# Two-layer modulated transformer trunk with dilated and latent attention plus MLP

A Trainium2 kernel in Tile, and a series of changes to it. Each change is traced through the code, then its result is given.

The kernel runs two layers, each with four pairs of dilated heads, four pairs of latent heads, an output projection and a squared-ReLU MLP, over 512 tokens kept transposed in `xT`. Weights arrive by SP DMAs, mostly into `raw` tiles; `split` cuts them into a high part on ScalarE and a low part on GpSimd, and `mm3` adds three TensorE products into a PSUM bank. Layer 0 opens with a `tc.manual_schedule` block that fixes the code order of SP, DVE, Activation and Pool while modulation rows, the first norm and the first projections run. After it, `weave` emits the preparation of one head pair between the steps of another, and `run` interleaves the first preparations of layer 1. Tracked data dependencies and slot releases order most of the rest, and `tc.keep_in_program_order` pins single instructions.

## The inputs

The reference program's inputs, by name, type and shape:

~~~text
x: float32 [1, 512, 1024]
c: float32 [1, 1024]
positions: int32 [1, 512]
w_mod: float32 [2, 1024, 6144]
b_mod: float32 [2, 6144]
g_norm_mix: float32 [2, 1024]
w_in: float32 [2, 1024, 1952]
g_q_dil: float32 [2, 64]
g_k_dil: float32 [2, 64]
g_cq: float32 [2, 256]
w_q_up: float32 [2, 256, 768]
g_ckv: float32 [2, 128]
w_kv_up: float32 [2, 128, 1024]
g_q_nope: float32 [2, 64]
g_q_rope: float32 [2, 32]
g_k_nope: float32 [2, 64]
g_k_rope: float32 [2, 32]
w_out: float32 [2, 1024, 1024]
g_norm_mlp: float32 [2, 1024]
w_mlp_in: float32 [2, 1024, 4096]
w_mlp_out: float32 [2, 4096, 1024]
~~~

## The kernel

This version passes the check below.

~~~python
import math
from contextlib import ExitStack
import numpy as np
import concourse.bass as bass
import concourse.tile as tile
from concourse import mybir
from concourse._compat import with_exitstack
F32 = mybir.dt.float32
F32R = mybir.dt.float32r
I32 = mybir.dt.int32
AF = mybir.ActivationFunctionType
OP = mybir.AluOpType
AX = mybir.AxisListType
L = 2
D = 1024
S = 512
H = 8
EPS = 1e-6
NQ, NR = 64, 32
W_C = 416
CFGS = ((128, 1), (512, 4), (2048, 16))
SLOPES = [2.0 ** (-8.0 * (h + 1) / H) for h in range(H)]
C_BMOD, C_GMIX, C_GMLP, C_GQD, C_GKD, C_GCQ, C_GCKV, C_GQN, C_GKN, N_COL = 0, 48, 56, 64, 65, 66, 68, 69, 70, 71
NRM = (('AAGG', 'GAGA'), ('GAGA', 'GAVG'))
TUNE = dict(
    F0=(0, 0), F1=(6.4, 2.33), T0=(3.23, 2.08), T1=(8.8, 8.8), M0=(0, 0), M1=(4, 4), M2=(4.1, 4.1),
    M3=(6.5, 6.55), LD0=(5, 5), LD1=(9, 9), LM=(6.45, 7.11), LO=(7.2, 7.2), OD0=(3.1, 3.1), OD1=(5.1, 5.1),
    OL0=(3.5, 3.5), OL1=(10.04, 10.04), MV0=(1.5,), MV1=(3.75,), MV2=(5.37,), MV3=(8,), MV4=(0.62,),
    MV5=(6.55,), MP0=(3.45,), MP1=(8.6,), W0=(13.54,), W1=(29.5,), W2=(33,),
)
@with_exitstack
def trunk(ctx: ExitStack, tc: tile.TileContext, a):
    nc = tc.nc
    tn = lambda k: TUNE[k][min(lay[0], len(TUNE[k]) - 1)]
    lay = [0]
    V, A, G, T, SY = nc.vector, nc.scalar, nc.gpsimd, nc.tensor, nc.sync
    const = ctx.enter_context(tc.tile_pool(name="const", bufs=1))
    pool = ctx.enter_context(tc.tile_pool(name="pool", bufs=1))
    psum = ctx.enter_context(tc.tile_pool(name="psum", bufs=1, space=bass.MemoryType.PSUM))
    dram = ctx.enter_context(tc.tile_pool(name="dram", bufs=1, space=bass.MemoryType.DRAM))
    uid = [0]
    def nm(p):
        uid[0] += 1
        return f"{p}{uid[0]}"
    BUFS = dict(h=8, qk=8, ot=8, pt=4, zz=2, raw=3, wh=4, wl=4, P=3, b=2, s=2, o=1, st=9, hs=9,
                mm=4, sc=2, tr=2)
    def t4(tag, shape, dt=F32R):
        return pool.tile(list(shape), dt, tag=tag, bufs=BUFS[tag], name=nm(tag))
    def s2(shape=(128, 512), dt=F32, tag="s"):
        return pool.tile(list(shape), dt, tag=tag, bufs=BUFS[tag], name=nm(tag))
    def small(n, tag="st"):
        return pool.tile([128, n], F32, tag=tag, bufs=BUFS[tag], name=nm(tag))
    def ps(tag, shape=(128, 512)):
        return psum.tile(list(shape), F32, tag=tag, bufs=BUFS[tag], name=nm(tag))
    def f(ap):
        return ap.bitcast(F32)
    def rot(i):
        return const.tile([128, 4, 2, 16], F32, tag=f"rot{i}", name=nm("rot"))
    def col(n, name):
        return const.tile([128, n], F32, name=nm(name))
    posc = const.tile([128, 4], I32, name="posc")
    inv = col(16, "inv")
    posr = s2([128, S], I32)
    A.dma_start(posc, a["pos"].rearrange("(t p) -> p t", p=128))
    A.dma_start(inv, bass.AP(tensor=a["inv"].tensor, offset=a["inv"].offset, ap=[[0, 128], [1, 16]]))
    A.dma_start(posr, bass.AP(tensor=a["pos"].tensor, offset=a["pos"].offset, ap=[[0, 128], [1, S]]))
    cs = col(8, "cs")
    SY.dma_start(cs, a["c"].rearrange("(k p) -> p k", p=128))
    ident = const.tile([128, 128], F32, name="ident")
    SY.dma_start(ident, a["ident"])
    xT = [const.tile([128, S], F32, name=f"x{j}") for j in range(8)]
    for j in range(8):
        SY.dma_start(xT[j], a["xT"][j])
    cols = [col(N_COL, f"cols{l}") for l in range(L)]
    SY.dma_start(cols[0], a["cols"][0])
    ones = const.tile([128, 128], F32, name="ones")
    V.memset(ones, 1.0)
    epsc = col(1, "eps")
    V.memset(epsc, EPS)
    def exp_tables():
        pre = A.preload_act_table_set("natural_log_exp_and_others")
        tc.keep_in_program_order(pre)
        ctx.enter_context(tc.issue_after(pre.ins))
    exp_tables()
    e = small(8)
    A.activation(e, cs, AF.Exp, scale=-1.0)
    V.tensor_scalar(e, e, 1.0, None, op0=OP.add)
    V.reciprocal(e, e)
    V.tensor_tensor(cs, cs, e, op=OP.mult)
    cb = const.tile([128, D], F32, name="cb")
    cbp = [ps("tr") for _ in range(2)]
    for i in range(2):
        dg = s2([128, 4, 128], tag="P")
        for k in range(4):
            V.tensor_scalar(dg[:, k], ident, cs[:, 4 * i + k:4 * i + k + 1], None, op0=OP.mult)
        T.matmul(cbp[i], ones, dg.rearrange("p k c -> p (k c)"), start=True, stop=True)
    sines = const.tile([128, 2, 4, 16], F32, name="sines")
    sin, cos = sines[:, 0], sines[:, 1]
    pf = col(4, "pf")
    def rotary():
        G.tensor_copy(pf, posc)
        ang, kf, w_ = sin, cos, s2([128, 4, 16])
        for t in range(4):
            G.tensor_scalar(ang[:, t], inv, pf[:, t:t + 1], 0.0, op0=OP.mult, op1=OP.add)
        G.tensor_scalar(kf, ang, 1.0 / (2 * math.pi), 12582912.0, op0=OP.mult, op1=OP.add)
        G.tensor_scalar(kf, kf, -12582912.0, 0.0, op0=OP.add, op1=OP.add)
        c1 = 6.28125
        c2 = float(np.float32(np.round((2 * math.pi - c1) * 2.0 ** 20) / 2.0 ** 20))
        c3 = 2 * math.pi - c1 - c2
        for cc in (c1, c2, c3):
            G.tensor_scalar(w_, kf, -cc, 0.0, op0=OP.mult, op1=OP.add)
            G.tensor_tensor(ang, ang, w_, op=OP.add)
        PI_ = 3.1415925
        G.tensor_scalar(ang, ang, PI_, -PI_, op0=OP.min, op1=OP.max)
        A.activation(kf, ang, AF.Abs)
        G.tensor_scalar(kf, kf, -1.0, math.pi / 2, op0=OP.mult, op1=OP.add)
    modc = [col(48, f"mod{l}") for l in range(L)]
    amix = [col(8, f"am{l}") for l in range(L)]
    amlp = [col(8, f"al{l}") for l in range(L)]
    def mod_load(l, i, tag):
        w = t4(tag, [128, D], F32)
        SY.dma_start(w, a["wmod"][l, i])
        return w
    def mod_block(l, i, tag="raw", pool_=False, pin=False):
        out = modc[l][:, i:i + 1]
        w = mod_load(l, i, tag)
        if pool_:
            G.tensor_tensor(w, w, cb, op=OP.mult)
            A.activation(w, w, AF.Copy, accum_out=out)
        else:
            r = V.scalar_tensor_tensor(w, w, 1.0, cb, op0=OP.mult, op1=OP.mult, accum_out=out)
            if pin:
                tc.keep_in_program_order(r)
    def mod_gate(l, second):
        i = 24 * second + 16
        V.tensor_tensor(modc[l][:, i:i + 8], modc[l][:, i:i + 8], cols[l][:, C_BMOD + i:C_BMOD + i + 8], op=OP.add)
    def mod_norm(l, second):
        b0 = 24 * second
        for i in (b0, b0 + 8):
            V.tensor_tensor(modc[l][:, i:i + 8], modc[l][:, i:i + 8], cols[l][:, C_BMOD + i:C_BMOD + i + 8], op=OP.add)
        g0 = C_GMLP if second else C_GMIX
        V.scalar_tensor_tensor((amlp if second else amix)[l], modc[l][:, b0 + 8:b0 + 16], 1.0,
                               cols[l][:, g0:g0 + 8], op0=OP.add, op1=OP.mult)
    gb0 = col(8, "gb0")
    V.scalar_tensor_tensor(gb0, cols[0][:, C_BMOD + 8:C_BMOD + 16], 1.0, cols[0][:, C_GMIX:C_GMIX + 8], op0=OP.add, op1=OP.mult)
    mraw = const.tile([128, 2, 16], F32, name="mraw")
    def first_norm(j):
        am, sh, t = amix[0][:, j:j + 1], modc[0][:, j:j + 1], small(2)
        gain = cols[0][:, C_GMIX + j:C_GMIX + j + 1]
        A.activation(t[:, 0:1], mraw[:, 0, 8 + j:9 + j], AF.Identity, bias=gb0[:, j:j + 1], scale=gain)
        A.activation(t[:, 1:2], mraw[:, 0, j:j + 1], AF.Identity, bias=cols[0][:, C_BMOD + j:C_BMOD + j + 1])
        A.activation(am, mraw[:, 1, 8 + j:9 + j], AF.Identity, bias=t[:, 0:1], scale=gain)
        A.activation(sh, mraw[:, 1, j:j + 1], AF.Identity, bias=t[:, 1:2])
    modq = []
    def queue_mod(l, second, gate):
        b0 = 24 * second + (16 if gate else 0)
        n = 8 if gate else 16
        for i in range(n):
            def fn(i=i, **kw):
                mod_block(l, b0 + i, **kw)
                if i == n - 1:
                    mod_gate(l, second) if gate else mod_norm(l, second)
            modq.append(fn)
    for l, second, gate in ((0, 0, 1), (0, 1, 0), (0, 1, 1), (1, 0, 0), (1, 0, 1), (1, 1, 0), (1, 1, 1)):
        queue_mod(l, second, gate)
    def next_mod(**kw):
        if modq:
            modq.pop(0)(**kw)
    def rsqrt_tiny(v, n, bank):
        y, t, r = bank[:, 512 - n:512], small(n), small(n)
        A.activation(t, v, AF.Ln, bias=epsc)
        A.activation(y, t, AF.Exp, scale=-0.5)
        V.scalar_tensor_tensor(t, v, EPS, y, op0=OP.add, op1=OP.mult)
        V.scalar_tensor_tensor(t, t, -0.5, y, op0=OP.mult, op1=OP.mult)
        V.scalar_tensor_tensor(r, t, 1.5, y, op0=OP.add, op1=OP.mult)
        return r
    def split(raw, n, tags=("wh", "wl"), keep=False):
        hi, lo = t4(tags[0], [128, 1024])[:, :n], t4(tags[1], [128, 1024])[:, :n]
        ra = A.activation(hi, raw, AF.Copy)
        rg = G.tensor_tensor(lo, raw, f(hi), op=OP.subtract)
        if keep:
            tc.keep_in_program_order(ra)
            tc.keep_in_program_order(rg)
        return hi, lo
    def load(src, n, raw="raw", keep=False):
        raw = t4(raw, [128, 1024], F32)[:, :n]
        r = SY.dma_start(raw, src)
        if keep:
            tc.keep_in_program_order(r)
        return raw
    def load_split(src, n, keep=False, tags=("wh", "wl")):
        return split(load(src, n, keep=keep), n, tags, keep=keep)
    def mm3(out, sh, sl, mh, ml, first, last):
        T.matmul(out, sh, mh, start=first, stop=False)
        T.matmul(out, sl, mh, start=False, stop=False)
        T.matmul(out, sh, ml, start=False, stop=last)
    HALF = [slice(0, 256), slice(256, 512)]
    def inv_rms(p, v, t):
        A.activation(t, p, AF.Ln, bias=epsc, scale=1.0 / D)
        V.tensor_scalar(v, p, 1.0 / D, EPS, op0=OP.mult, op1=OP.add)
        A.activation(p, t, AF.Exp, scale=-0.5)
        V.tensor_tensor(t, v, p, op=OP.mult)
        V.scalar_tensor_tensor(t, t, -0.5, p, op0=OP.mult, op1=OP.mult)
        V.scalar_tensor_tensor(p, t, 1.5, p, op0=OP.add, op1=OP.mult)
    def square_sum(acc, hf):
        part = ps("sc")[:, :256]
        A.activation(part, xT[0][:, hf], AF.Square)
        for j in range(1, 8):
            sq = s2([128, 256])
            A.activation(sq, xT[j][:, hf], AF.Square)
            V.tensor_tensor(acc if j == 7 else part, part, sq, op=OP.add)
    def norm_chunk(j, hf, y, A_, b_, hh, hl, on_pool):
        n = hf.stop - hf.start
        u = s2([128, n], tag="b") if on_pool else ps("sc")[:, :n]
        hi, lo = hh[j // 2][:, j % 2, hf], hl[j // 2][:, j % 2, hf]
        ga, be = A_[:, j:j + 1], b_[:, j:j + 1]
        if on_pool:
            V.tensor_tensor(u, xT[j][:, hf], y, op=OP.mult)
            A.activation(hi, u, AF.Identity, bias=be, scale=ga)
            G.tensor_scalar(u, u, ga, be, op0=OP.mult, op1=OP.add)
            G.tensor_tensor(lo, u, f(hi), op=OP.subtract)
        else:
            V.scalar_tensor_tensor(u, xT[j][:, hf], ga, y, op0=OP.mult, op1=OP.mult)
            A.activation(hi, u, AF.Identity, bias=be)
            V.scalar_tensor_tensor(lo, u, be, f(hi), op0=OP.add, op1=OP.subtract)
    def norm(hf, A_, b_, hh, hl):
        w = s2([128, 2, 256], tag="P")
        acc, v = s2([128, 256], tag="P"), w[:, 0]
        t = w[:, 1]
        square_sum(acc, hf)
        p = ps("tr")
        y, y0 = p[:, 0:256], p[:, 256:512]
        T.matmul(y, ones, acc, start=True, stop=True)
        V.tensor_scalar(v, y, 1.0 / D, EPS, op0=OP.mult, op1=OP.add)
        A.activation(t, v, AF.Ln)
        A.activation(y0, t, AF.Exp, scale=-0.5)
        V.tensor_tensor(t, v, y0, op=OP.mult)
        V.scalar_tensor_tensor(t, t, -0.5, y0, op0=OP.mult, op1=OP.mult)
        V.scalar_tensor_tensor(y, t, 1.5, y0, op0=OP.add, op1=OP.mult)
        for j in range(8):
            norm_chunk(j, hf, y, A_, b_, hh, hl, j % 2)
    def new_h():
        hh, hl = [], []
        for i in range(4):
            hh.append(t4("h", [128, 2, S]))
            hl.append(t4("h", [128, 2, S]))
        return hh, hl
    bias_d = [dram.tile([4, 128, S], F32, name=f"bias{h}") for h in range(8)]
    def positions():
        part = []
        for src, n, tile_ in ((posr, S, lambda dt: t4("ot", [128, 2, S], dt)),
                              (posc, 4, lambda dt: const.tile([128, 2, 4], dt, name=nm("pc")))):
            it = tile_(I32)
            V.tensor_scalar(it[:, 0], src, 16, None, op0=OP.arith_shift_right)
            V.tensor_scalar(it[:, 1], src, 65535, None, op0=OP.bitwise_and)
            ft = it.bitcast(F32) if n == S else tile_(F32)
            V.tensor_copy(ft, it)
            part.append(ft)
        row, clm = part
        V.tensor_scalar(clm[:, 0], clm[:, 0], -65536.0, None, op0=OP.mult)
        V.tensor_scalar(clm[:, 1], clm[:, 1], -1.0, None, op0=OP.mult)
        return row, clm
    def distances(row, clm):
        dist = [t4("ot", [128, 2, S], F32) for _ in range(2)]
        for qb in range(4):
            d, t = dist[qb // 2][:, qb % 2], s2()
            tc.keep_in_program_order(G.tensor_scalar(d, row[:, 0], 65536.0, clm[:, 0, qb:qb + 1], op0=OP.mult, op1=OP.add))
            G.tensor_scalar(t, row[:, 1], 1.0, clm[:, 1, qb:qb + 1], op0=OP.mult, op1=OP.add)
            G.tensor_tensor(d, d, t, op=OP.add)
        return dist
    def head(l, h, hd, score, bias, vals, o):
        pt = [(t4("pt", [128, 4, 256]), t4("pt", [128, 4, 256])) for _ in range(2)]
        for qb in range(4):
            sc = ps("sc")
            score(hd, sc, qb)
            m, l_, r_ = (small(1, "hs") for _ in range(3))
            P = s2(tag="P")
            if bias:
                b = s2(tag="b")
                if l == 0:
                    dist, g = bias
                    A.activation(b, dist[qb // 2][:, qb % 2], AF.Abs, scale=SLOPES[h])
                    G.tensor_tensor(b, b, g[:, 384 - 128 * qb:896 - 128 * qb], op=OP.add)
                    SY.dma_start(bias_d[h][qb], b)
                else:
                    SY.dma_start(b, bias_d[h][qb])
                V.tensor_tensor_reduce(P, sc, b, op0=OP.add, op1=OP.min, scale=1.0, scalar=3e38, accum_out=m)
                A.activation(P, P, AF.Exp, bias=m, scale=-1.0, accum_out=l_)
            else:
                V.tensor_reduce(m, sc, axis=AX.X, op=OP.max, negate=True)
                A.activation(P, sc, AF.Exp, bias=m, scale=1.0, accum_out=l_)
            V.reciprocal(r_, l_)
            e_ = NRM[l][bool(bias)][qb]
            if e_ == "A":
                A.activation(P, P, AF.Copy, scale=r_)
            elif e_ == "V":
                V.tensor_scalar(P, P, r_, None, op0=OP.mult)
            else:
                G.tensor_scalar(P, P, r_, 0.0, op0=OP.mult, op1=OP.add)
            tr = ps("tr", (128, 4, 128))
            for kc in range(4):
                T.transpose(tr[:, kc], P[:, kc * 128:(kc + 1) * 128], ident)
            c0 = (qb % 2) * 128
            hi, lo = (t[:, :, c0:c0 + 128] for t in pt[qb // 2])
            A.activation(hi, tr, AF.Copy)
            V.tensor_tensor(lo, tr, f(hi), op=OP.subtract)
            yield
        po = ps("tr")
        for qh in range(2):
            for kc in range(4):
                for w in range(2):
                    T.matmul(po[:, HALF[qh]], vals(hd, kc), pt[qh][w][:, kc], start=(kc == 0 and w == 0), stop=(kc == 3 and w == 1))
        r = slice(64 * hd, 64 * hd + 64)
        A.activation(o[r], po[64:128], AF.Copy)
        V.tensor_tensor(o[r], po[0:64], o[r], op=OP.add)
        yield
    hh, hl = new_h()
    bias0 = None
    for l in range(L):
        cl = cols[l]
        lay[0] = l
        def hx(t, k, c0, c1):
            return t[k // 2][:, k % 2, c0:c1]
        OT = []
        sm = (NQ + NR) ** -0.5
        kcol, mcol = col(1, "kcol"), col(1, "mcol")
        def gains():
            V.tensor_tensor(kcol, cl[:, C_GQD:C_GQD + 1], cl[:, C_GKD:C_GKD + 1], op=OP.mult)
            V.tensor_scalar(kcol, kcol, -(64.0 ** -0.5), None, op0=OP.mult)
            V.memset(mcol, sm)
            V.tensor_tensor(mcol[:64], cl[:64, C_GQN:C_GQN + 1], cl[:64, C_GKN:C_GKN + 1], op=OP.mult)
            V.tensor_scalar(mcol[:64], mcol[:64], sm, None, op0=OP.mult)
        def group(src, n):
            ws = {}
            def put(i, hi, lo):
                ws[i] = (hi.rearrange("p (k n) -> p k n", k=2), lo.rearrange("p (k n) -> p k n", k=2))
            def load(i, keep=False, tags=("wh", "wl")):
                put(i, *load_split(src[i], 2 * n, keep, tags))
            def step(bank, k, tb):
                mm3(bank, hx(hh, k, tb * 128, tb * 128 + 128), hx(hl, k, tb * 128, tb * 128 + 128),
                    ws[k // 2][0][:, k % 2], ws[k // 2][1][:, k % 2], k == 0, k == 7)
            return [lambda i=i, **kw: load(i, **kw) for i in range(4)], step, put
        def blocks(w, n, step, chain, tags=("mm",) * 4):
            for tb in range(4):
                st = {}
                def mm(k, tb=tb, st=st):
                    if k == 0:
                        st["b"] = ps(tags[tb])
                    step(st["b"][:, :n], k, tb)
                w["mm"].append([lambda k=k, mm=mm: mm(k) for k in range(8)])
                w["chain"].append(lambda tb=tb, st=st: chain(tb, st["b"]))
        def dil_prep(pr, k_outer=False):
            w = dict(mm=[], chain=[])
            w["load"], step, w["put"] = group(a["win"][l, pr], 384)
            R = {}
            def chain(tb, bank):
                half, t = tb // 2, tb % 2
                if tb == 0:
                    R["QS"], R["KH"], R["KL"] = (t4("qk", [128, 2, S]) for _ in range(3))
                    R["VD"] = t4("qk", [128, 4, 2, 2, 64])
                if t == 0:
                    R[half] = t4("pt" if pr == 0 else "zz", [128, 2, 4, 2, 64], F32)
                nb = 2 if l == 0 else 1
                if t == 0 or nb == 1:
                    R["sq"], R["bank"] = s2([128, 4 * nb, 64]), []
                sq, got = R["sq"], R["bank"]
                got.append((t, bank))
                A.activation(sq[:, 4 * len(got) - 4:4 * len(got)].rearrange("p h d -> p (h d)"), bank[:, 0:256],
                             AF.Square, scale=1.0 / 8)
                def values():
                    src = bank[:, 256:384].rearrange("p (h d) -> p h d", h=2)
                    vt = R["VD"][:, tb]
                    A.activation(vt[:, :, 0], src, AF.Copy)
                    V.tensor_tensor(vt[:, :, 1], src, f(vt[:, :, 0]), op=OP.subtract)
                if nb == 2:
                    values()
                if len(got) == nb:
                    v = small(4 * nb)
                    V.tensor_reduce(v, sq, axis=AX.X, op=OP.add)
                    rs = rsqrt_tiny(v, 4 * nb, bank)
                    for u, (t_, bk) in enumerate(got):
                        src = bk[:, 0:256].rearrange("p (h o d) -> p h o d", h=4, o=1).to_broadcast([128, 4, 2, 64])
                        scl = rs[:, 4 * u:4 * u + 4].rearrange("p (h o d) -> p h o d", o=1, d=1).to_broadcast([128, 4, 2, 64])
                        V.tensor_tensor(R[half][:, t_], src, scl, op=OP.mult)
                if nb == 1:
                    values()
            def tail(half):
                dq = R[half]
                for is_k in range(2):
                    tr = ps("mm", (128, 2, 2, 128))
                    for hd in range(2):
                        for t in range(2):
                            T.transpose(tr[:, hd, t], dq[:, t, 2 * is_k + hd].rearrange("p a b -> p (a b)"), ident)
                    src = tr.rearrange("p h t c -> p h (t c)")
                    if is_k:
                        kh, kl = R["KH"][:, :, HALF[half]], R["KL"][:, :, HALF[half]]
                        A.activation(kh, src, AF.Copy, scale=kcol)
                        V.scalar_tensor_tensor(kl, src, kcol, f(kh), op0=OP.mult, op1=OP.subtract)
                    else:
                        q = R["QS"][:, :, HALF[half]]
                        A.activation(q, src, AF.Copy)
                        V.tensor_tensor(q[64:128], src[64:128], f(q[64:128]), op=OP.subtract)
            def score(hd, sc, qb):
                q = R["QS"][:, hd, qb * 128:(qb + 1) * 128]
                T.matmul(sc, q, R["KH"][:, hd], start=True, stop=False)
                T.matmul(sc, q, R["KL"][:, hd], start=False, stop=True)
            w["score"], w["vals"] = score, lambda hd, kc: R["VD"][:, kc, hd].rearrange("p a b -> p (a b)")
            w["tail"] = [lambda half=half: tail(half) for half in range(2)]
            if k_outer:
                w["step"], w["do_chain"] = step, chain
            else:
                blocks(w, 384, step, chain, ("mm", "mm", "sc", "sc") if pr == 0 else ("mm",) * 4)
            return w
        def rope_tables(src, is_k):
            g = const.tile([128, NR], F32, tag="gr", name=nm("gr"))
            SY.dma_start(g, bass.AP(tensor=src.tensor, offset=src.offset, ap=[[0, 128], [1, NR]]))
            C = rot(2 * is_k)
            Sn = rot(2 * is_k + 1)
            ga = g[:, 0:16].rearrange("p (o d) -> p o d", o=1).to_broadcast([128, 4, 16])
            gb = g[:, 16:32].rearrange("p (o d) -> p o d", o=1).to_broadcast([128, 4, 16])
            tc.keep_in_program_order(G.tensor_tensor(C[:, :, 0], cos, ga, op=OP.mult))
            tc.keep_in_program_order(G.tensor_tensor(C[:, :, 1], cos, gb, op=OP.mult))
            tc.keep_in_program_order(G.tensor_tensor(Sn[:, :, 0], sin, gb, op=OP.mult))
            G.tensor_scalar(Sn[:, :, 0], Sn[:, :, 0], -1.0, 0.0, op0=OP.mult, op1=OP.add)
            tc.keep_in_program_order(G.tensor_tensor(Sn[:, :, 1], sin, ga, op=OP.mult))
            return C, Sn
        lat = {}
        def latent():
            w = dict(mm=[], chain=[])
            w["load"], step, w["put"] = group(a["winc"][l], W_C)
            def chain(tb, bank):
                if tb == 0:
                    lat["kr"] = const.tile([128, 4, NR], F32, tag="kr", name=nm("kr"))
                    lat["cn"] = [t4("zz", [128, 2, 384], F32) for _ in range(2)]
                kr, cn = lat["kr"], lat["cn"][tb // 2][:, tb % 2]
                sq = s2()
                v = small(3)
                for i, (c0, c1_) in enumerate(((0, 256), (256, 384), (384, 416))):
                    A.activation(sq[:, c0:c1_], bank[:, c0:c1_], AF.Square, scale=(c1_ - c0) ** -0.5, accum_out=v[:, i:i + 1])
                rs = rsqrt_tiny(v, 3, bank)
                V.tensor_scalar(cn[:, 0:256], bank[:, 0:256], rs[:, 0:1], None, op0=OP.mult)
                V.tensor_scalar(cn[:, 256:384], bank[:, 256:384], rs[:, 1:2], None, op0=OP.mult)
                V.tensor_scalar(kr[:, tb], bank[:, 384:416], rs[:, 2:3], None, op0=OP.mult)
            blocks(w, W_C, step, chain)
            w["step"], w["do_chain"] = step, chain
            def tail():
                cn = lat["cn"]
                lat["CT"] = []
                for i in range(3):
                    tr = ps("mm", (128, 4, 128))
                    for tb in range(4):
                        T.transpose(tr[:, tb], cn[tb // 2][:, tb % 2, i * 128:(i + 1) * 128], ident)
                    ct = t4("ot", [128, 2, S])
                    src = tr.rearrange("p t c -> p (t c)")
                    g = cl[:, C_GCQ + i:C_GCQ + i + 1]
                    A.activation(ct[:, 0], src, AF.Copy, scale=g)
                    V.scalar_tensor_tensor(ct[:, 1], src, g, f(ct[:, 0]), op0=OP.mult, op1=OP.subtract)
                    lat["CT"].append(ct)
            def rope():
                lat["Cq"], lat["Sq"] = rope_tables(a["gqr"][l], 0)
                Ck, Sk = rope_tables(a["gkr"][l], 1)
                krot = lat["krot"] = rot(4)
                kv_ = lat["kr"].rearrange("p t (a d) -> p t a d", a=2)
                t1 = s2([128, 4, 2, 16])
                G.tensor_tensor(krot, kv_, Ck, op=OP.mult)
                G.tensor_tensor(t1[:, :, 0], kv_[:, :, 1], Sk[:, :, 0], op=OP.mult)
                G.tensor_tensor(t1[:, :, 1], kv_[:, :, 0], Sk[:, :, 1], op=OP.mult)
                G.tensor_tensor(krot, krot, t1, op=OP.add)
            w["tail"], w["rope"] = tail, rope
            return w
        def mla_prep(pr):
            R = {}
            def load():
                R["w"] = load_split(a["wup"][l, pr], 640)
            def mm(tb):
                CT, (wh, wl) = lat["CT"], R["w"]
                tk = slice(tb * 128, tb * 128 + 128)
                bk = R[tb] = ps("mm")
                mm3(bk[:, 0:256], CT[2][:, 0, tk], CT[2][:, 1, tk], wh[:, 384:640], wl[:, 384:640], True, True)
                for k in range(2):
                    mm3(bk[:, 256:448], CT[k][:, 0, tk], CT[k][:, 1, tk], wh[:, k * 192:(k + 1) * 192],
                        wl[:, k * 192:(k + 1) * 192], k == 0, k == 1)
            def chain(tb):
                Cq, Sq, krot = lat["Cq"], lat["Sq"], lat["krot"]
                half, t = tb // 2, tb % 2
                if tb == 0:
                    R["QH"], R["QL"], R["MH"], R["ML"] = (t4(("h", "qk")[pr % 2], [128, 2, S]) for _ in range(4))
                    R["VM"] = t4("qk", [128, 4, 2, 2, 64])
                bk = R[tb]
                if t == 0:
                    R["sq"] = s2([128, 2, 4, 64])
                    R["sr"] = const.tile([128, 2, 2, 32], F32, tag="sr", name=nm("sr"))
                    R["n", half] = t4("zz", [128, 2, 4, 96], F32)
                sq, sr = R["sq"], R["sr"]
                A.activation(sq[:, t].rearrange("p h d -> p (h d)"), bk[:, 128:384], AF.Square, scale=NQ ** -0.5)
                A.activation(sr[:, t].rearrange("p h d -> p (h d)"), bk[:, 384:448], AF.Square, scale=NR ** -0.5)
                src = bk[:, 0:128].rearrange("p (h d) -> p h d", h=2)
                vt = R["VM"][:, tb]
                A.activation(vt[:, :, 0], src, AF.Copy)
                V.tensor_tensor(vt[:, :, 1], src, f(vt[:, :, 0]), op=OP.subtract)
                if t == 0:
                    return
                v = small(12)
                V.tensor_reduce(v[:, 0:8], sq.rearrange("p t h d -> p (t h) d"), axis=AX.X, op=OP.add)
                V.tensor_reduce(v[:, 8:12], sr.rearrange("p t h d -> p (t h) d"), axis=AX.X, op=OP.add)
                rs = rsqrt_tiny(v, 12, bk)
                n9 = R["n", half]
                xr = s2([128, 2, 2, 2, 32])
                for u in range(2):
                    bu = R[tb - 1 + u]
                    V.tensor_tensor(xr[:, 0, u], bu[:, 384:448].rearrange("p (h d) -> p h d", h=2),
                                    rs[:, 8 + 2 * u:10 + 2 * u].rearrange("p (h o) -> p h o", o=1).to_broadcast([128, 2, 32]), op=OP.mult)
                    V.tensor_tensor(n9[:, u, :, 0:64], bu[:, 128:384].rearrange("p (h d) -> p h d", h=4),
                                    rs[:, 4 * u:4 * u + 4].rearrange("p (h o) -> p h o", o=1).to_broadcast([128, 4, 64]), op=OP.mult)
                x0 = xr[:, 0].rearrange("p t h (a d) -> p t h a d", a=2)
                x1 = xr[:, 1].rearrange("p t h (a d) -> p t h a d", a=2)
                two = slice(tb - 1, tb + 1)
                def tb4(t_):
                    return t_.rearrange("p t (o d) -> p t o d", o=1).to_broadcast([128, 2, 2, 16])
                for i in range(2):
                    G.tensor_tensor(x1[:, :, :, i], x0[:, :, :, 1 - i], tb4(Sq[:, two, i]), op=OP.mult)
                for i in range(2):
                    G.tensor_tensor(x0[:, :, :, i], x0[:, :, :, i], tb4(Cq[:, two, i]), op=OP.mult)
                G.tensor_tensor(n9[:, :, 2:4, 64:96], xr[:, 0], xr[:, 1], op=OP.add)
                G.tensor_copy(n9[:, :, 0:2, 64:96],
                              krot[:, two].rearrange("p t (o a) d -> p t o (a d)", o=1).to_broadcast([128, 2, 2, 32]))
            def tail(half):
                n96 = R["n", half]
                for is_k in range(2):
                    tr = ps("mm", (128, 2, 2, 128))
                    for hd in range(2):
                        for t in range(2):
                            T.transpose(tr[:96, hd, t], n96[:, t, (0 if is_k else 2) + hd], ident)
                    src = tr.rearrange("p h t c -> p h (t c)")[:96]
                    dh, dl = (R["MH"], R["ML"]) if is_k else (R["QH"], R["QL"])
                    dh, dl = dh[:96, :, HALF[half]], dl[:96, :, HALF[half]]
                    if is_k:
                        A.activation(dh, src, AF.Copy, scale=mcol[:96])
                        V.scalar_tensor_tensor(dl, src, mcol[:96], f(dh), op0=OP.mult, op1=OP.subtract)
                    else:
                        A.activation(dh, src, AF.Copy)
                        V.tensor_tensor(dl, src, f(dh), op=OP.subtract)
            def score(hd, sc, qb):
                qs = slice(qb * 128, (qb + 1) * 128)
                mm3(sc, R["QH"][:96, hd, qs], R["QL"][:96, hd, qs], R["MH"][:96, hd], R["ML"][:96, hd], True, True)
            return dict(load=[load], mm=[[lambda tb=tb: mm(tb)] for tb in range(4)],
                        chain=[lambda tb=tb: chain(tb) for tb in range(4)], tail=[lambda h=h: tail(h) for h in range(2)],
                        score=score, vals=lambda hd, kc: R["VM"][:, kc, hd].rearrange("p a b -> p (a b)"))
        def heads(st, w):
            pr, bias = st % 4, (bias0 if l == 0 else True) if st < 4 else None
            o = s2(tag="o")
            for hd in range(2):
                yield from head(l, 2 * pr + hd, hd, w["score"], bias, w["vals"], o)
            ot = t4("h" if st in (2, 3) else "ot", [128, 2, S])
            A.activation(ot[:, 0], o, AF.Copy)
            G.tensor_tensor(ot[:, 1], o, f(ot[:, 0]), op=OP.subtract)
            OT.append(ot)
        gt1 = modc[l][:, 16:24]
        def add_x(j, hf, p, gt):
            V.scalar_tensor_tensor(xT[j][:, hf], p, gt[:, j:j + 1], xT[j][:, hf], op0=OP.mult, op1=OP.add)
        wo = {}
        def out_load(half, jj):
            hi, lo = load_split(a["wout"][l, half, jj], 1024, tags=("zz", "zz") if half and jj == 3 else ("wh", "wl"))
            wo[half, jj] = (hi.rearrange("p (j k m) -> p j k m", j=2, k=4), lo.rearrange("p (j k m) -> p j k m", j=2, k=4))
        def out_dil(j):
            wh, wl = wo[0, j // 2]
            p = ps("mm")
            for k in range(4):
                mm3(p, wh[:, j % 2, k], wl[:, j % 2, k], OT[k][:, 0], OT[k][:, 1], k == 0, k == 3)
            add_x(j, slice(0, S), p, gt1)
        def run(events):
            for _, fn in sorted(events, key=lambda x: x[0]):
                fn()
        def weave(main, events):
            ev = sorted(events, key=lambda x: x[0])
            i = 0
            for _ in main:
                i += 1
                while ev and ev[0][0] < i:
                    ev.pop(0)[1]()
            for _, fn in ev:
                fn()
        def spread(fns, p0, p1):
            return [(p0 + (p1 - p0) * i / max(1, len(fns) - 1), fn) for i, fn in enumerate(fns)]
        def flow(w, p0, p1):
            d = (p1 - p0) / 4
            ev = []
            for tb in range(4):
                b0 = p0 + d * tb
                ev += spread(w["mm"][tb], b0, b0 + 0.9 * d) + [(b0 + 0.95 * d, w["chain"][tb])]
            return ev
        PR = {i: dil_prep(i, l == 0 and i == 0) for i in range(4)}
        PR.update({4 + i: mla_prep(i) for i in range(4)})
        W = latent()
        if l == 0:
            p = ps("sc")
            v, t = s2(tag="b"), s2(tag="b")
            us = [t4("pt", [128, 2, S], F32) for _ in range(4)]
            ml, wr = {}, {}
            def mods(k):
                ml[8 + k] = mod_load(0, 8 + k, "qk")
                ml[k] = mod_load(0, k, "qk")
            def weights(i):
                raw = ("raw", "zz")[i % 2]
                wr[i] = load(a["win"][0, 0, i], 768, raw), load(a["winc"][0, i], 2 * W_C, raw)
            def splits(i):
                PR[0]["put"](i, *split(wr[i][0], 768))
                W["put"](i, *split(wr[i][1], 2 * W_C, ("ot", "ot") if i < 2 else ("wh", "wl")))
            def mod_mul(i):
                for w in range(2):
                    c = slice(512 * w, 512 * w + 512)
                    V.scalar_tensor_tensor(ml[i][:, c], ml[i][:, c], 1.0, cbp[w], op0=OP.mult, op1=OP.mult,
                                           accum_out=mraw[:, w, i:i + 1])
            E = mybir.EngineType
            with tc.manual_schedule(engines={E.SP, E.DVE, E.Activation, E.Pool}):
                for k in range(8):
                    mods(k)
                    if k % 2 == 0:
                        weights(k // 2)
                rotary()
                sq0, sqp = s2(tag="o"), ps("mm")
                A.activation(sqp, xT[0], AF.Square)
                for j in range(1, 8):
                    sq = s2(tag="P")
                    A.activation(sq, xT[j], AF.Square)
                    V.tensor_tensor(sq0 if j == 7 else sqp, sqp, sq, op=OP.add)
                T.matmul(p, ones, sq0, start=True, stop=True)
                banks = [ps("mm") for _ in range(4)]
                lbanks = [ps("sc")]
                A.activation(sines, sines, AF.Sin)
                exp_tables()
                row, clm = positions()
                splits(0)
                mod_mul(8)
                mod_mul(0)
                inv_rms(p, v, t)
                for k in range(8):
                    u = us[k // 2][:, k % 2]
                    hi, lo = hh[k // 2][:, k % 2], hl[k // 2][:, k % 2]
                    ga, be = amix[0][:, k:k + 1], modc[0][:, k:k + 1]
                    V.tensor_tensor(u, xT[k], p, op=OP.mult)
                    first_norm(k)
                    A.activation(hi, u, AF.Identity, bias=be, scale=ga)
                    A.activation(u, u, AF.Identity, bias=be, scale=ga)
                    G.tensor_tensor(lo, u, f(hi), op=OP.subtract)
                    if k % 2 == 0 and k < 6:
                        splits(k // 2 + 1)
                    if k < 7:
                        mod_mul(9 + k)
                        mod_mul(k + 1)
                    for tb in range(4):
                        PR[0]["step"](banks[tb][:, :384], k, tb)
                    W["step"](lbanks[0][:, :W_C], k, 0)
                g = t4("ot", [128, 896], F32)
                SY.dma_start(g, a["lnc"])
                wr1 = [load(a["win"][0, 1, i], 768) for i in range(2)]
            gains()
            lbanks.append(ps("sc"))
            for k in range(8):
                W["step"](lbanks[1][:, :W_C], k, 1)
            for tb in range(4):
                PR[0]["do_chain"](tb, banks[tb])
            bias0 = distances(row, clm), g
            for i in range(2):
                PR[1]["put"](i, *split(wr1[i], 768))
            for tb in (2, 3):
                lbanks.append(ps("mm"))
                for k in range(8):
                    W["step"](lbanks[tb][:, :W_C], k, tb)
            for i in range(2):
                tc.keep_in_program_order(A.activation(cb[:, 512 * i:512 * i + 512], cbp[i], AF.Copy))
            for fn in PR[0]["tail"]:
                fn()
            for tb in range(4):
                W["do_chain"](tb, lbanks[tb])
            W["tail"]()
            for l2 in range(1, L):
                SY.dma_start(cols[l2], a["cols"][l2])
        else:
            gains()
            for fn in PR[0]["load"]:
                fn()
            for i in range(4):
                W["load"][i](tags=("pt", "pt") if i == 3 else ("ot", "ot"))
            ev = []
            for n, (w, tb) in enumerate(((PR[0], 0), (PR[0], 1), (W, 0), (W, 1), (PR[0], 2), (PR[0], 3), (W, 2), (W, 3))):
                ev += spread(w["mm"][tb], 4 * n, 4 * n + 3.6) + [(4 * n + 3.8, w["chain"][tb])]
            run(ev + [(tn("W0"), PR[0]["tail"][0]), (tn("W1"), PR[0]["tail"][1]), (tn("W2"), W["tail"]), (tn("W2"), W["rope"])])
        for st in range(8):
            ev = []
            nx = PR.get(st + 1)
            if st == 0:
                if l == 0:
                    ev += spread(PR[1]["load"][2:], -2, -1)
                else:
                    ev += spread(PR[1]["load"], -2, -1)
            if st < 3:
                ev += flow(nx, tn("F0"), tn("F1")) + [(tn("T0"), nx["tail"][0]), (tn("T1"), nx["tail"][1])]
            elif nx:
                ev += flow(nx, tn("M0"), tn("M1")) + [(tn("M2"), nx["tail"][0]), (tn("M3"), nx["tail"][1])]
            if st < 2:
                ev += spread(PR[st + 2]["load"], tn("LD0"), tn("LD1"))
            elif st < 6:
                ev += [(tn("LM"), PR[st + 2]["load"][0])]
            if st >= 3 and st < 7:
                ev += [(tn("LO"), lambda jj=st - 3: out_load(0, jj))]
            if st >= 4:
                ev += [(tn("OD0"), lambda j=2 * (st - 4): out_dil(j)), (tn("OD1"), lambda j=2 * (st - 4) + 1: out_dil(j))]
            if st == 7:
                ev += spread([lambda jj=jj: out_load(1, jj) for jj in range(4)], tn("OL0"), tn("OL1"))
            if l == 0 and st == 1:
                ev += [(2, W["rope"])]
            if l == 0:
                on_dve = ("MV0", "MV1", "MV2", "MV3") if st < 3 else ("MV4", "MV5") if 4 <= st < 7 else ()
                on_pool = ("MP0", "MP1") if 4 <= st < 7 else ()
                ev += [(tn(x), lambda: next_mod(pin=True)) for x in on_dve]
                ev += [(tn(x), lambda: next_mod(pool_=True)) for x in on_pool]
            weave(heads(st, PR[st]), ev)
        h2h, h2l = new_h()
        def out_lat(j, p, hf, ks, first, last):
            wh, wl = wo[1, j // 2]
            for k in ks:
                mm3(p, wh[:, j % 2, k], wl[:, j % 2, k], OT[4 + k][:, 0, hf], OT[4 + k][:, 1, hf],
                    first and k == ks[0], last and k == ks[-1])
        hf, held = HALF[0], {}
        for j in (4, 5, 6, 7, 0, 1, 2, 3):
            p = ps("mm")[:, :256]
            out_lat(j, p, hf, (0, 1, 2), True, j >= 4)
            if j >= 4:
                add_x(j, hf, p, gt1)
            else:
                held[j] = p
        for j in range(8):
            p = held[j] if j < 4 else ps("mm")[:, :256]
            out_lat(j, p, hf, (3,), j >= 4, True)
            add_x(j, hf, p, gt1)
        norm(hf, amlp[l], modc[l][:, 24:32], h2h, h2l)
        hf = HALF[1]
        for j in range(8):
            p = ps("mm")[:, :256]
            out_lat(j, p, hf, (0, 1, 2, 3), True, True)
            add_x(j, hf, p, gt1)
        norm(hf, amlp[l], modc[l][:, 24:32], h2h, h2l)
        gt2 = modc[l][:, 40:48]
        if l + 1 < L:
            hh, hl = new_h()
        def mlp1_post(p, hf, r2):
            n = hf.stop - hf.start
            r = s2([128, n], tag="P")
            A.activation(r, p, AF.Relu)
            V.scalar_tensor_tensor(p, p, 0.0, r, op0=OP.max, op1=OP.mult)
            A.activation(r2[:, 0, hf], r, AF.Square)
            V.tensor_tensor(r2[:, 1, hf], p, f(r2[:, 0, hf]), op=OP.subtract)
        def w1_tile(i):
            tags = ("wh", "wl") if i >= 4 else ("pt", "pt") if i < 2 else ("qk", "qk")
            return tuple(t.rearrange("p (k m) -> p k m", k=8) for t in load_split(a["w1"][l, i], 1024, tags=tags))
        R2 = {}
        def mlp1(i, hf, w):
            n = hf.stop - hf.start
            p = ps("mm")[:, :n]
            for k in range(8):
                mm3(p, w[0][:, k], w[1][:, k], hx(h2h, k, hf.start, hf.stop), hx(h2l, k, hf.start, hf.stop), k == 0, k == 7)
            mlp1_post(p, hf, R2[i])
        FULL = slice(0, S)
        for grp in ((0, 8), (8, 16), (16, 24), (24, 28), (28, 32)):
            rng = range(*grp)
            ws = [w1_tile(i) for i in range(8)] if grp[0] == 0 else []
            for i in rng:
                R2[i] = t4(("qk", "ot")[i % 2], [128, 2, S])
            rest = rng
            if grp[0] == 0:
                for hf in HALF:
                    for i in range(8):
                        mlp1(i, hf, ws[i])
                        if l == 0 and hf.start and i:
                            next_mod(tag="pt", pin=True)
                            if i == 7:
                                next_mod(tag="pt", pin=True)
                rest = ()
            for i in rest:
                mlp1(i, FULL, w1_tile(i))
                if l == 0:
                    next_mod(tag="pt", pin=True)
                    next_mod(tag="pt", pin=True)
            if grp[1] - grp[0] == 8:
                for j in range(8):
                    w = tuple(t.rearrange("p (k m) -> p k m", k=8) for t in load_split(a["w2a"][l, grp[0] // 8, j], 1024))
                    p = ps("mm")
                    for k in range(8):
                        r2 = R2[grp[0] + k]
                        mm3(p, w[0][:, k], w[1][:, k], r2[:, 0], r2[:, 1], k == 0, k == 7)
                    add_x(j, FULL, p, gt2)
            else:
                gi = (grp[0] - 24) // 4
                ws = []
                for hf in ((FULL,) if gi == 0 else HALF):
                    n = hf.stop - hf.start
                    for j in range(8):
                        if j % 2 == 0 and len(ws) < 4:
                            ws.append(tuple(t.rearrange("p (j k m) -> p j k m", j=2, k=4)
                                            for t in load_split(a["w2b"][l, gi, j // 2], 1024)))
                        w = ws[j // 2]
                        p = ps("mm")[:, :n]
                        for k in range(4):
                            r2 = R2[grp[0] + k]
                            mm3(p, w[0][:, j % 2, k], w[1][:, j % 2, k], r2[:, 0, hf], r2[:, 1, hf], k == 0, k == 3)
                        add_x(j, hf, p, gt2)
                        if gi == 1 and l == L - 1:
                            SY.dma_start(a["out"][j][:, hf], xT[j][:, hf])
                    if gi == 1 and l + 1 < L:
                        norm(hf, amix[l + 1], modc[l + 1][:, 0:8], hh, hl)
def _layout(i):
    g = {k: np.ascontiguousarray(np.asarray(v)) for k, v in i.items()}
    ct = np.ascontiguousarray
    f32 = np.float32
    r = {}
    r["xT"] = ct(g["x"][0].T).reshape(8, 128, S)
    r["c"] = g["c"][0]
    r["pos"] = g["positions"][0]
    r["wmod"] = ct(g["w_mod"].transpose(0, 2, 1)).reshape(L, 48, 128, D)
    def cols(v):
        return v.reshape(L, -1, 128).transpose(0, 2, 1)
    def pad(v):
        return np.concatenate([v, np.zeros((L, 128 - v.shape[1]), f32)], 1)[:, :, None]
    def twice(v):
        return np.concatenate([v, v], 1)[:, :, None]
    r["cols"] = ct(np.concatenate([
        cols(g["b_mod"]), cols(g["g_norm_mix"]), cols(g["g_norm_mlp"]), twice(g["g_q_dil"]), twice(g["g_k_dil"]),
        cols(g["g_cq"]), cols(g["g_ckv"]), pad(g["g_q_nope"]), pad(g["g_k_nope"])], 2))
    w = g["w_in"].reshape(L, 4, 2, 128, -1)
    r["win"] = ct(w[..., :1536].reshape(L, 4, 2, 128, 3, 4, 128).transpose(0, 5, 1, 3, 2, 4, 6)).reshape(L, 4, 4, 128, 768)
    r["winc"] = ct(w[..., 1536:].transpose(0, 1, 3, 2, 4)).reshape(L, 4, 128, 2 * W_C)
    q = g["w_q_up"].reshape(L, 2, 128, 4, 2, 96)
    q = np.concatenate([q[..., :64].reshape(L, 2, 128, 4, 128), q[..., 64:].reshape(L, 2, 128, 4, 64)], -1)
    kv = g["w_kv_up"].reshape(L, 128, 4, 2, 128)
    kv = np.concatenate([kv[..., 64:].reshape(L, 128, 4, 128), kv[..., :64].reshape(L, 128, 4, 128)], -1)
    r["wup"] = ct(np.concatenate([q.transpose(0, 3, 2, 1, 4).reshape(L, 4, 128, 384), kv.transpose(0, 2, 1, 3)], -1))
    r["gqr"], r["gkr"] = g["g_q_rope"], g["g_k_rope"]
    r["wout"] = ct(g["w_out"].reshape(L, 2, 4, 128, 4, 2, 128).transpose(0, 1, 4, 3, 5, 2, 6)).reshape(L, 2, 4, 128, 1024)
    r["w1"] = ct(g["w_mlp_in"].reshape(L, 8, 128, 32, 128).transpose(0, 3, 2, 1, 4)).reshape(L, 32, 128, 1024)
    w2 = g["w_mlp_out"]
    r["w2a"] = ct(w2[:, :3072].reshape(L, 3, 8, 128, 8, 128).transpose(0, 1, 4, 3, 2, 5)).reshape(L, 3, 8, 128, 1024)
    r["w2b"] = ct(w2[:, 3072:].reshape(L, 2, 4, 128, 4, 2, 128).transpose(0, 1, 4, 3, 5, 2, 6)).reshape(L, 2, 4, 128, 1024)
    r["ident"] = np.eye(128, dtype=f32)
    rel = np.abs(np.arange(896)[None, :] - 384 - np.arange(128)[:, None])
    n = sum(((rel % d == 0) & (rel // d <= wd // (2 * d))).astype(int) for wd, d in CFGS)
    r["lnc"] = np.where(n > 0, -np.log(np.maximum(n, 1)), 1e30).astype(f32)
    r["inv"] = (np.float32(10000.0) ** (-np.arange(16, dtype=f32) / np.float32(16))).astype(f32)
    return r
def kernel(**inputs):
    import concourse.bacc as bacc
    from concourse.bass_utils import run_bass_kernel_spmd
    nc = bacc.Bacc("TRN2", target_bir_lowering=False, num_devices=1)
    arrays, aps = {}, {}
    for name, v in _layout(inputs).items():
        arrays[f"in_{name}_dram"] = v
        aps[name] = nc.dram_tensor(f"in_{name}_dram", v.shape, mybir.dt.from_np(v.dtype), kind="ExternalInput").ap()
    aps["out"] = nc.dram_tensor("out_0_dram", (8, 128, S), F32, kind="ExternalOutput").ap()
    with tile.TileContext(nc, schedule_with_timeline_sim=True) as tc:
        trunk(tc, aps)
    r = run_bass_kernel_spmd(nc, [arrays], core_ids=[0])
    return np.ascontiguousarray(r.results[0]["out_0_dram"].reshape(D, S).T)[None]
~~~

## The check

Each version is built for the chip and then run in the instruction-level simulator with its race detector on. The run must end, and the outputs must be finite and agree with the reference within bounds. A version can fail by a data race (a PSUM bank conflict among them), a semaphore race, a deadlock, NaN or inf, wrong values, a read of memory that it has not written, or a refusal by the build. The simulator fills memory that was never written with NaN and refuses most reads of bytes that still belong to an earlier tile. Tile gives a tile its slot at its first write; tiles of one tag take their slots in the order in which the code first writes them, while other ready work may be reordered; a deadlock over slots is found when the kernel is built.

## Change 1, to the kernel above

~~~diff
--- before.py
+++ after.py
@@ -419,10 +419,10 @@
             ga = g[:, 0:16].rearrange("p (o d) -> p o d", o=1).to_broadcast([128, 4, 16])
             gb = g[:, 16:32].rearrange("p (o d) -> p o d", o=1).to_broadcast([128, 4, 16])
             tc.keep_in_program_order(G.tensor_tensor(C[:, :, 0], cos, ga, op=OP.mult))
-            tc.keep_in_program_order(G.tensor_tensor(C[:, :, 1], cos, gb, op=OP.mult))
-            tc.keep_in_program_order(G.tensor_tensor(Sn[:, :, 0], sin, gb, op=OP.mult))
+            G.tensor_tensor(C[:, :, 1], cos, gb, op=OP.mult)
+            G.tensor_tensor(Sn[:, :, 0], sin, gb, op=OP.mult)
             G.tensor_scalar(Sn[:, :, 0], Sn[:, :, 0], -1.0, 0.0, op0=OP.mult, op1=OP.add)
-            tc.keep_in_program_order(G.tensor_tensor(Sn[:, :, 1], sin, ga, op=OP.mult))
+            G.tensor_tensor(Sn[:, :, 1], sin, ga, op=OP.mult)
             return C, Sn
         lat = {}
         def latent():
@@ -651,18 +651,17 @@
                     for tb in range(4):
                         PR[0]["step"](banks[tb][:, :384], k, tb)
                     W["step"](lbanks[0][:, :W_C], k, 0)
-                g = t4("ot", [128, 896], F32)
-                SY.dma_start(g, a["lnc"])
-                wr1 = [load(a["win"][0, 1, i], 768) for i in range(2)]
             gains()
+            g = t4("ot", [128, 896], F32)
+            tc.keep_in_program_order(SY.dma_start(g, a["lnc"]))
             lbanks.append(ps("sc"))
             for k in range(8):
                 W["step"](lbanks[1][:, :W_C], k, 1)
             for tb in range(4):
                 PR[0]["do_chain"](tb, banks[tb])
             bias0 = distances(row, clm), g
-            for i in range(2):
-                PR[1]["put"](i, *split(wr1[i], 768))
+            for fn in PR[1]["load"][:2]:
+                fn(keep=True)
             for tb in (2, 3):
                 lbanks.append(ps("mm"))
                 for k in range(8):
~~~

The change lifts the order pin from three `rope_tables` multiplies, moves the `lnc` load past `gains()`, and replaces the early `wr1` loads with pinned calls to `PR[1]["load"][:2]`. Two things are to be checked: whether the `gr` and `rot` tiles get slots and stay live without those pins, and whether the pinned loads and splits can obtain `raw`, `wh` and `wl` slots where they now stand.

Tag `gr` has one slot, and so has each `rot{i}` tag. In `rope_tables` one DMA writes `g` and four Pool multiplies read it. They need only `cos`, `sin`, `g` and two `rot` tiles: `rot0` and `rot1` in the first call, `rot2` and `rot3` in the second. The second `gr` load waits for four multiplies that stand before it and wait for nothing after it. A slot is released only after all its accessors, so each tile stays live without pins. The in-place negation is ordered by its bytes.

Tag `raw` has three slots. The block writes four `raw` tiles, and `splits(0)` and `splits(2)` read them all, so both pinned loads find slots. The moved `lnc` load finds one of the eight `ot` slots, since `it`, four `W` halves, `g` and two `dist` tiles fill them in code order. `wh` and `wl` have four slots each. The `PR[0]` pairs are last read by `PR[0]["step"]` inside the block. Only groups 2 and 3 of `W` stay live for `tb` 2 and 3. Two held plus two new make four, so no pinned split waits for a later `W["step"]`.

Verdict: it passes the check.

Result: the version passed the check.

## Change 2, on top of change 1

~~~diff
--- before.py
+++ after.py
@@ -651,9 +651,10 @@
                     for tb in range(4):
                         PR[0]["step"](banks[tb][:, :384], k, tb)
                     W["step"](lbanks[0][:, :W_C], k, 0)
+                g = t4("ot", [128, 896], F32)
+                SY.dma_start(g, a["lnc"])
+                wr1 = [load(a["win"][0, 1, i], 768) for i in range(2)]
             gains()
-            g = t4("ot", [128, 896], F32)
-            tc.keep_in_program_order(SY.dma_start(g, a["lnc"]))
             lbanks.append(ps("sc"))
             for k in range(8):
                 W["step"](lbanks[1][:, :W_C], k, 1)
~~~

The change moves the `lnc` load back into the manually scheduled block, restores the two `wr1` loads beside it, and keeps the later pinned `PR[1]["load"][:2]` calls. Two things are to be checked: whether the `raw` slots of the unread `wr1` tiles are released for the later loads, and whether `g` can take an `ot` slot in its place in the block and stay intact until `bias0` is last read.

Tag `raw` has three slots. `weights(0)` and `weights(2)` write four tiles, which `splits(0)` and `splits(2)` read. The two `wr1` tiles follow on SP; their DMA is their only accessor, and release follows the last accessor, so their slots come back when those DMAs end. The pinned loads come later in code and wait only for such releases of earlier tiles. No split inside the block reads `wr1`, so nothing waits backwards.

In code order the `ot` tiles are `it` (1), the `W` halves of `splits(0)` and `splits(1)` (4), `g` (1) and the two `dist` tiles: eight tiles for eight slots. On SP, `g` follows the `mods` and `weights` loads, whose releases come from `mod_mul` and `splits`, and those use only `ot` tiles written before `g`. The next `ot` writers are three `CT` tiles and the outputs of stages 0 and 1. They take the five slots of `it` and the `W` halves, freed by `distances` and by `W["step"]`. Thus `g` keeps its slot through stage 3, where `bias0` is last read.

Verdict: it passes the check.

Result: the version passed the check.

## Change 3, on top of change 2

~~~diff
--- before.py
+++ after.py
@@ -661,8 +661,8 @@
             for tb in range(4):
                 PR[0]["do_chain"](tb, banks[tb])
             bias0 = distances(row, clm), g
-            for fn in PR[1]["load"][:2]:
-                fn(keep=True)
+            for i in range(2):
+                PR[1]["put"](i, *split(wr1[i], 768))
             for tb in (2, 3):
                 lbanks.append(ps("mm"))
                 for k in range(8):
~~~

The change replaces the two pinned `PR[1]["load"]` calls with unpinned splits of the `wr1` tiles already loaded in the manual block. Two things are to be checked: whether `PR[1]["put"]` receives the same weights under the same indices, and whether the unpinned splits obtain `wh` and `wl` slots, and free the `raw` ones, without a circular wait on the `W["step"]` matmuls.

`wr1[i]` is loaded from `a["win"][0, 1, i]` with 768 columns. `PR[1]["load"][i]` in the version it starts from loads `src[i]` of `a["win"][l, pr]`, with `l` 0 and `pr` 1, at `2 * n` = 768 columns. Both end in `put(i, hi, lo)`. Indices 0 and 1 come from here and 2 and 3 from `PR[1]["load"][2:]`, so `ws[k // 2]` exists for all eight `k`, with the same values.

Each split writes one `wh` and one `wl` tile, of four slots each. The `PR[0]` pairs are last read by `PR[0]["step"]`, earlier in code. Groups 2 and 3 of `W` hold two slots until `W["step"]` at `tb` 3. That leaves two of each tag for the two splits. Their only other inputs are the finished `wr1` loads, so they wait for no later matmul, and `W["step"]` reads nothing of theirs. After the Activation copy and the Pool subtract of each split, its `raw` slot is released for the loads of stage 0.

Verdict: it passes the check.

Result: the version passed the check.

## Change 4, on top of change 1

~~~diff
--- before.py
+++ after.py
@@ -419,10 +419,10 @@
             ga = g[:, 0:16].rearrange("p (o d) -> p o d", o=1).to_broadcast([128, 4, 16])
             gb = g[:, 16:32].rearrange("p (o d) -> p o d", o=1).to_broadcast([128, 4, 16])
             tc.keep_in_program_order(G.tensor_tensor(C[:, :, 0], cos, ga, op=OP.mult))
-            G.tensor_tensor(C[:, :, 1], cos, gb, op=OP.mult)
-            G.tensor_tensor(Sn[:, :, 0], sin, gb, op=OP.mult)
+            tc.keep_in_program_order(G.tensor_tensor(C[:, :, 1], cos, gb, op=OP.mult))
+            tc.keep_in_program_order(G.tensor_tensor(Sn[:, :, 0], sin, gb, op=OP.mult))
             G.tensor_scalar(Sn[:, :, 0], Sn[:, :, 0], -1.0, 0.0, op0=OP.mult, op1=OP.add)
-            G.tensor_tensor(Sn[:, :, 1], sin, ga, op=OP.mult)
+            tc.keep_in_program_order(G.tensor_tensor(Sn[:, :, 1], sin, ga, op=OP.mult))
             return C, Sn
         lat = {}
         def latent():
~~~

The change pins three more Pool multiplies in `rope_tables`, the ones that write `C[:, :, 1]`, `Sn[:, :, 0]` and `Sn[:, :, 1]`, to program order. Two things are to be checked: whether the pinned order admits a schedule in which each `gr` and `rot` slot is released before its next writer, and whether the unpinned negation of `Sn[:, :, 0]` still falls between its producer and its readers.

Each call writes one `gr` tile, and four Pool multiplies read it, in code order into `C[:, :, 0]`, `C[:, :, 1]`, `Sn[:, :, 0]` and `Sn[:, :, 1]`. The calls use `rot0` and `rot1`, then `rot2` and `rot3`, one slot per tag. The second `gr` load waits for the first four multiplies, which precede it. In layer 1 the `rot` writers wait for readers in layer 0, namely `chain` of `mla_prep` and `rope`, all earlier in code. Pinned order and release order run the same way, so no multiply waits for a later one.

The negation reads and writes `Sn[:, :, 0]`, so its bytes put it after the pinned multiply into that half. The readers, `Sk[:, :, 0]` in `rope` and `tb4(Sq[:, two, i])` at `i` 0, follow it in code and depend on those bytes. The multiply into `Sn[:, :, 1]` touches other columns, so its bytes do not tie it to the negation. The Trainium skill's GPSIMD page gives each core its own 16 partitions, and producer and readers use the same ones.

Verdict: it passes the check.

Result: the version passed the check.

## Change 5, to the kernel above

~~~diff
--- before.py
+++ after.py
@@ -617,6 +617,9 @@
                     mods(k)
                     if k % 2 == 0:
                         weights(k // 2)
+                g = t4("ot", [128, 896], F32)
+                SY.dma_start(g, a["lnc"])
+                wr1 = [load(a["win"][0, 1, i], 768) for i in range(2)]
                 rotary()
                 sq0, sqp = s2(tag="o"), ps("mm")
                 A.activation(sqp, xT[0], AF.Square)
~~~

The change adds an earlier `lnc` load into `g` and two earlier `wr1` loads before `rotary()`, leaving the later copies of these lines in place. Two things are to be checked: whether the added `raw` loads can get slots in the fixed SP order without a circular wait, and whether the added `ot` tile frees its slot for the `ot` tiles written after it.

Tag `raw` has three slots. `weights(0)` and `weights(2)` write four tiles, and the added `wr1` loads write the fifth and sixth. `splits(0)` and `splits(2)` release the first four without reading `wr1`, so the `raw` counts close no circle.

The added `g` has no reader, because the name is bound again, so its slot would come back once its DMA ends. Its place decides. It is now the first `ot` tile in code, so `it` in `positions()` cannot be written before it. On SP its DMA follows all sixteen `mods` loads. `mods(0)` to `mods(3)` fill the eight `qk` slots, and `ml[12]` waits for `mod_mul(8)` to release `ml[8]`. On DVE `mod_mul(8)` follows `V.tensor_scalar(it[:, 0], src, 16, None, op0=OP.arith_shift_right)`, which waits for `g`, which stands behind `ml[12]`. The circle is closed.

`distances` never gets `row`, so the pinned Pool multiplies behind it never free the one `gr` slot for the second `rope_tables` load.

Verdict: it deadlocks.

Result: the version deadlocked.

~~~text
DeadlockException: Deadlock detected!
Tile qk49_182 (needed by I-183, InstDMACopy from kernel.py::122) is waiting for a slot of tag 'qk' of pool 'pool' (bufs=8); all of that tag's slots are held by qk37_158, qk38_160, qk41_166, qk42_168, qk43_170, qk44_172, qk47_178, qk48_180.
Tile gr315_1375 (needed by I-1376, InstDMACopy from kernel.py::416) is waiting for a slot of tag 'gr' of pool 'const' (bufs=1); all of that tag's slots are held by gr312_1366.
If the tiles on a line above must be live at the same time, raise bufs= for their tag or give some of them another tag.
  line 862, in kernel: with tile.TileContext(nc, schedule_with_timeline_sim=True) as tc:
~~~

## Change 6, to the kernel above

~~~diff
--- before.py
+++ after.py
@@ -662,7 +662,7 @@
                 PR[0]["do_chain"](tb, banks[tb])
             bias0 = distances(row, clm), g
             for i in range(2):
-                PR[1]["put"](i, *split(wr1[i], 768))
+                PR[1]["load"][i](keep=True)
             for tb in (2, 3):
                 lbanks.append(ps("mm"))
                 for k in range(8):
~~~

The change replaces the two splits of `wr1` with pinned calls to `PR[1]["load"][i]`, which load the weights again, and leaves the `wr1` loads unread. Two things are to be checked: whether the `raw` slots of the unread `wr1` tiles are released for the new loads, and whether the pinned load and split instructions can all be scheduled given the `wh` and `wl` slots still held.

The two `wr1` tiles have one accessor each, their own DMA. Tag `raw` has three slots, and a slot is released after the last accessor. The four tiles of `weights(0)` and `weights(2)` are read by `splits(0)` and `splits(2)` inside the block. Once `splits(2)` and the `wr1` DMAs end, no earlier tile needs `raw` any longer, so both new loads get slots. They fetch `src[i]`, which is `a["win"][0, 1, i]` at 768 columns, so `put` receives the same weights.

In code order the block writes six `wh` tiles: groups 0, 1 and 2 of `PR[0]`, group 2 of `W`, then group 3 of each. The `PR[0]` groups are done after `PR[0]["step"]` at `k` 1, 3, 5 and 7, all earlier in code. Groups 2 and 3 of `W` remain until `W["step"]` at `tb` 3. Two of four slots are held, and the pinned splits take the other two; `wl` counts the same. The pinned instructions therefore wait only for earlier work, and the later `W["step"]` calls read nothing of theirs.

Verdict: it passes the check.

Result: the version passed the check.
